# A change to a kernel

A Trainium2 kernel in Tile. Each change is traced through the code before it is run; then its result is given, and at the end why.

## The inputs

From the reference program:

~~~python
D_MODEL = 1024
BATCH = 1
SEQ = 512
DEPTH = 1
MEM_LEN = 256
EPS = 1e-6
CONV_WIDTH = 4
SSD_EXPAND = 2
SSD_WIDTH = SSD_EXPAND * D_MODEL
SSD_HEAD_DIM = 64
SSD_HEADS = SSD_WIDTH // SSD_HEAD_DIM
SSD_GROUPS = 4
SSD_STATE = 128
SSD_CHUNK = 128
SSD_CONV_CH = SSD_WIDTH + 2 * SSD_GROUPS * SSD_STATE
LRU_WIDTH = 3 * D_MODEL // 2
LRU_BLOCKS = 16
LRU_BLOCK = LRU_WIDTH // LRU_BLOCKS
LRU_C = 8.0
MEM_HEADS = 4
MEM_HEAD_DIM = D_MODEL // MEM_HEADS
N_BRANCH = 3
SPLIT_POINTS = (
    SSD_WIDTH,
    SSD_WIDTH + SSD_CONV_CH,
    SSD_WIDTH + SSD_CONV_CH + SSD_HEADS,
    SSD_WIDTH + SSD_CONV_CH + SSD_HEADS + LRU_WIDTH,
    SSD_WIDTH + SSD_CONV_CH + SSD_HEADS + 2 * LRU_WIDTH,
    SSD_WIDTH + SSD_CONV_CH + SSD_HEADS + 2 * LRU_WIDTH + D_MODEL,
)
IN_WIDTH = SSD_WIDTH + SSD_CONV_CH + SSD_HEADS + 2 * LRU_WIDTH + D_MODEL + N_BRANCH * D_MODEL
kernel_name = "hybrid_ssd_rglru_memxattn_gated_block"
_first_inputs = setup_inputs
~~~

The reference program's inputs, by name, type and shape:

~~~text
x: float32 [1, 512, 1024]
mem: float32 [1, 256, 1024]
norm_g: float32 [1, 1024]
w_in: float32 [1, 1024, 12320]
ssd_conv_w: float32 [1, 4, 3072]
ssd_conv_b: float32 [1, 3072]
ssd_dt_bias: float32 [1, 32]
ssd_a_log: float32 [1, 32]
ssd_d: float32 [1, 32]
ssd_norm_g: float32 [1, 4, 512]
lru_conv_w: float32 [1, 4, 1536]
lru_conv_b: float32 [1, 1536]
lru_w_a: float32 [1, 16, 96, 96]
lru_b_a: float32 [1, 16, 96]
lru_w_x: float32 [1, 16, 96, 96]
lru_b_x: float32 [1, 16, 96]
lru_lambda: float32 [1, 1536]
mem_norm_g: float32 [1, 1024]
w_kv: float32 [1, 1024, 2048]
w_br_ssd: float32 [1, 2048, 1024]
w_br_lru: float32 [1, 1536, 1024]
w_br_mem: float32 [1, 1024, 1024]
w_out: float32 [1, 1024, 1024]
final_g: float32 [1024]
~~~

## The kernel

This version passes the check below. Parts that the changes do not touch are left out, as marked.

~~~python
from contextlib import ExitStack, nullcontext
import concourse.bass as bass
import concourse.tile as tile
from concourse import mybir
from concourse._compat import with_exitstack
F32 = mybir.dt.float32
F32R = mybir.dt.float32r
BF16 = mybir.dt.bfloat16
AF = mybir.ActivationFunctionType
ALU = mybir.AluOpType
AX = mybir.AxisListType
PSUM = bass.MemoryType.PSUM
DRAM = bass.MemoryType.DRAM
P = 128
S = 512
D = 1024
KD = D // P
NCH = S // P
EPS = 1e-6
GROUPS = 4
HPG = 8
GCH = 512
MEM = 256
BLK = 96
OFF_Z = 0
OFF_XS = 2048
OFF_B = 4096
OFF_C = 4608
OFF_DT = 5120
OFF_LG = 5152
OFF_LX = 6688
OFF_Q = 8224
OFF_G = 9248
class WeightStream:
    def __init__(self, nc, raw_pool, w_pool, ahead, raw_ahead, lo_engines):
# ... lines 36 to 40 left out
        self.lo_engines = lo_engines
        self.raws = []
        self.subs = []
        self.raw_tiles = {}
        self.pairs = {}
        self.lo_now = None
        self.lo_of = {}
        self.n_raw = 0
        self.behind = nullcontext
        self.n_sub = 0
        self.n_used = 0
    def add_cols(self, src, c0, n):
        if n == 0:
            return
        width = P * n
        r = len(self.raws)
        self.raws.append((src[:, c0:c0 + width].rearrange("(k p) c -> p k c", p=P), KD, width))
        for s in range(n):
            self.lo_of[len(self.subs)] = self.lo_now
            self.subs.append((r, KD, P, slice(0, KD), slice(s * P, (s + 1) * P)))
    def add_rows(self, src, r0, rows, c0):
        k = rows // P
        r = len(self.raws)
        self.raws.append((src[r0:r0 + rows, c0:c0 + 512].rearrange("(k p) c -> p k c", p=P), k, 512))
        for s in range(k // 2):
            self.subs.append((r, 2, 512, slice(2 * s, 2 * s + 2), slice(0, 512)))
    def add_branch(self, src, r0, rows, c0):
        k = rows // P
        r = len(self.raws)
        self.raws.append((src[r0:r0 + rows, c0:c0 + 512].rearrange("(k p) c -> p k c", p=P), k, 512))
        for s in range(2):
            self.lo_of[len(self.subs)] = self.lo_now
            self.subs.append((r, k, 256, slice(0, k), slice(s * 256, (s + 1) * 256)))
    def _load(self, upto):
        while self.n_raw <= min(upto, len(self.raws) - 1):
            src, k, w = self.raws[self.n_raw]
            t = self.raw_pool.tile([P, k * w], F32, tag="raw", name=f"raw{self.n_raw}")
            v = t.rearrange("p (k c) -> p k c", k=k)
            self.nc.sync.dma_start(v, src)
            self.raw_tiles[self.n_raw] = v
            self.n_raw += 1
    def advance(self, upto):
        while self.n_sub <= min(upto, len(self.subs) - 1):
            i = self.n_sub
            r, k, w, ks, cs = self.subs[i]
            self._load(r + self.raw_ahead)
            src = self.raw_tiles[r][:, ks, cs]
            hi = self.w_pool.tile([P, k * w], F32R, tag="whi", name=f"whi{i}").rearrange("p (k c) -> p k c", k=k)
            lo = self.w_pool.tile([P, k * w], F32R, tag="wlo", name=f"wlo{i}").rearrange("p (k c) -> p k c", k=k)
            with self.behind() if i < 4 else nullcontext():
                self.nc.scalar.copy(hi, src)
            lo_engine = self.lo_of.get(i) or self.lo_engines[i % len(self.lo_engines)]
            lo_engine.tensor_sub(lo, src, hi)
            self.pairs[i] = (hi, lo)
            self.n_sub += 1
    def next(self):
        i = self.n_used
        self.n_used += 1
        self.advance(i + self.ahead)
        return self.pairs.pop(i)
class Order:
    def __init__(self):
        self.items = []
        self.t = 0.0
    def at(self, key, fn):
        self.items.append((key, len(self.items), fn))
    def pe(self, length, fn):
        self.at(self.t, fn)
        self.t += length
        return self.t
    def emit(self):
        for _, _, fn in sorted(self.items, key=lambda it: it[:2]):
            fn()
def spread(a_units, b_steps, part=1.0):
    na, nb = len(a_units), len(b_steps)
    done = 0
    for i, u in enumerate(a_units):
        u()
        want = min(nb, int((i + 1) * nb / (na * part) + 1e-6))
        while done < want:
            b_steps[done]()
            done += 1
    while done < nb:
        b_steps[done]()
        done += 1
# ... lines 126 to 133 left out
):
    nc = tc.nc
    x2, mem2, out2 = x[0], mem[0], out[0]
    w_in2, w_kv2 = w_in[0], w_kv[0]
    w_ssd2, w_lru2, w_mem2, w_out2 = w_br_ssd[0], w_br_lru[0], w_br_mem[0], w_out[0]
    cp = ctx.enter_context(tc.tile_pool(name="consts", bufs=1))
    hp = ctx.enter_context(tc.tile_pool(name="hT", bufs=1))
    rawp = ctx.enter_context(tc.tile_pool(name="rawp", bufs=2))
    wp = ctx.enter_context(tc.tile_pool(name="wp", bufs=3))
    accp = ctx.enter_context(tc.tile_pool(name="accp", bufs=1))
    ssd_ctx = ctx.enter_context(ExitStack())
    sc = ssd_ctx.enter_context(tc.tile_pool(name="ssdc", bufs=1))
    pp = ctx.enter_context(tc.tile_pool(name="pp", bufs=1, space=PSUM))
    dp = ctx.enter_context(tc.tile_pool(name="dp", bufs=1, space=DRAM))
    V, A, G, T = nc.vector, nc.scalar, nc.gpsimd, nc.tensor
    def ps(tag, bufs=1):
        ps.n += 1
        return pp.tile([P, 512], F32, tag=tag, name=f"{tag}{ps.n}", bufs=bufs)
    ps.n = 0
    ws = WeightStream(nc, rawp, wp, 2, 1, [G, G, V])
    ident = cp.tile([P, P], F32, name="ident")
    tri = sc.tile([P, P], F32, name="tri")
    sel = sc.tile([P, P], F32, name="sel")
# ... lines 157 to 162 left out
    ones = sc.tile([1, P], F32, name="ones")
    G.memset(ones, 1.0)
    hTh = hp.tile([P, KD, S], F32R, tag="hTh", name="hTh")
    hTl = hp.tile([P, KD, S], F32R, tag="hTl", name="hTl")
    def split(hi, lo, src, lo_engine):
        first = A.copy(hi, src)
        lo_engine.tensor_sub(lo, src, hi)
        return first
    def norm_setup(pool, g_row, tagp):
        gb = pool.tile([P, D], F32, tag="gb", name=f"{tagp}gb")
        nc.sync.dma_start(gb, g_row.partition_broadcast(P))
        return [gb[:, 0:512], gb[:, 512:1024]]
    def norm_load(pool, src2, c, tagp, bufs):
        xt = pool.tile([P, D], F32, tag="xt", name=f"{tagp}x{c}", bufs=bufs)
        nc.sync.dma_start(xt, src2[c * P:(c + 1) * P, :])
        return xt
    def norm_chunk(pool, xt, gb, c, dst_h, dst_l, tagp, tags, meanwhile=None):
        junk = pool.tile([P, D], BF16, tag="junk", name=f"{tagp}j{c}")
        st = pool.tile([P, 3], F32, tag="st", name=f"{tagp}st{c}", bufs=4)
        A.activation(junk, xt, AF.Square, accum_out=st[:, 0:1])
# ... lines 183 to 189 left out
        for kk in range(2):
            pt = ps(tags[kk % len(tags)])
            for j in range(4):
                k = kk * 4 + j
# ... lines 194 to 199 left out
    mhalf = cp.tile([P, 1], F32, name="mhalf")
    G.memset(mhalf, -0.5)
    par1 = sc.tile([P, 120], F32, name="par1")
    par2 = cp.tile([P, 72], F32, name="par2")
    parb = cp.tile([BLK, 32], F32, name="parb")
    nparb = cp.tile([BLK, 16], F32, name="nparb")
    dbc = sc.tile([P, 32], F32, name="dbc")
    nega = sc.tile([P, 32], F32, name="nega")
    dtb = sc.tile([P, 32], F32, name="dtb")
    cvec = cp.tile([P, 12], F32, name="cvec")
    cneg = cp.tile([P, 12], F32, name="cneg")
    acs = sc.tile([P, P], F32, name="acs")
    dtq = sc.tile([P, P], F32, name="dtq")
    dec = sc.tile([P, P], F32, name="dec")
    cdb = sc.tile([P, P], F32, name="cdb")
    ea = sc.tile([P, P], F32, name="ea")
    acs_d = dp.tile([P, P], F32, name="acs_d")
    def softplus(pool, dst, src, n, tagp):
        ax = pool.tile([P, n], F32, tag="sp1", name=f"{tagp}1")
        V.scalar_tensor_tensor(ax, src, -1.0, src, op0=ALU.mult, op1=ALU.max)
        e = pool.tile([P, n], F32, tag="sp2", name=f"{tagp}2")
        A.activation(e, ax, AF.Exp, scale=-1.0)
        r = pool.tile([P, n], F32, tag="sp3", name=f"{tagp}3")
        V.tensor_scalar_add(ax, e, 2.0)
        V.reciprocal(r, ax)
        z = pool.tile([P, n], F32, tag="sp4", name=f"{tagp}4")
        V.tensor_mul(z, e, r)
        w = pool.tile([P, n], F32, tag="sp5", name=f"{tagp}5")
# ... lines 228 to 231 left out
        V.scalar_tensor_tensor(r, r, 1.0, z, op0=ALU.add, op1=ALU.mult)
        V.tensor_scalar_max(e, src, 0.0)
        V.scalar_tensor_tensor(dst, r, 2.0, e, op0=ALU.mult, op1=ALU.add)
    def mm3(dst, pairs):
        n = len(pairs)
        for i, (lh, ll, rh, rl) in enumerate(pairs):
            T.matmul(dst, lhsT=lh, rhs=rh, start=(i == 0), stop=False)
            T.matmul(dst, lhsT=lh, rhs=rl, start=False, stop=False)
            T.matmul(dst, lhsT=ll, rhs=rh, start=False, stop=(i == n - 1))
    def proj(tag="pj", bufs=4):
        hi, lo = ws.next()
        pt = ps(tag, bufs)
        mm3(pt, [(hi[:, k, :], lo[:, k, :], hTh[:, k, :], hTl[:, k, :]) for k in range(KD)])
        return pt
    def rows_proj(lhs, nchunk, nk):
        pts = [ps("pj", 4) for _ in range(nchunk)]
        for kk in range(nk // 2):
            hi, lo = ws.next()
            for k2 in range(2):
                k = 2 * kk + k2
                lh, ll = lhs(k)
                for c in range(nchunk):
                    sl = slice(c * P, (c + 1) * P)
                    first, last = k == 0, k == nk - 1
                    T.matmul(pts[c], lhsT=lh[:, sl], rhs=hi[:, k2, :], start=first, stop=False)
# ... lines 257 to 259 left out
    def conv(acc, pt, wcol, bcol):
        A.activation(acc, pt, AF.Identity, scale=wcol(3), bias=bcol)
        for t in (2, 1, 0):
            k = 3 - t
            V.scalar_tensor_tensor(acc[:, k:S], pt[:, 0:S - k], wcol(t), acc[:, k:S],
                                   op0=ALU.mult, op1=ALU.add)
    def silu2(dst, src, pool, name):
        t = pool.tile([P, S], F32, tag="sil", name=name, bufs=2)
        A.activation(t, src, AF.Tanh, scale=0.5)
        V.scalar_tensor_tensor(dst, t, 1.0, src, op0=ALU.add, op1=ALU.mult)
    merged = accp.tile([P, KD, S], F32, name="merged")
    def spec_group(g, branch=None):
        ws.add_cols(w_in2, OFF_B + g * P, 1)
        ws.add_cols(w_in2, OFF_C + g * P, 1)
        ws.add_cols(w_in2, OFF_XS + g * GCH, 2)
        if branch is not None:
            spec_branch(w_ssd2, branch * GCH, GCH)
        ws.add_cols(w_in2, OFF_XS + g * GCH + 256, 2)
        if g > 0:
            for r in range(2):
                ws.add_rows(w_in2, r * 512, 512, OFF_Z + g * GCH)
    def spec_branch(w, r0, rows):
        for i in range(2):
            ws.add_branch(w, r0, rows, i * 512)
    def spec_gate(b, i0=0, i1=4):
        for i in range(i0, i1):
            ws.add_cols(w_in2, OFF_G + b * D + i * 256, 2)
    def spec_lru(off, u):
        ws.add_cols(w_in2, off + u * 384, 2)
        ws.add_cols(w_in2, off + u * 384 + 256, 1)
    spec_group(0)
    for g in range(GROUPS - 1):
        spec_group(g + 1, g - 1 if g > 0 else None)
    spec_gate(0, 0, 2)
    spec_branch(w_ssd2, 2 * GCH, GCH)
    spec_gate(0, 2, 4)
    ws.add_cols(w_in2, OFF_LX, 2)
    spec_branch(w_ssd2, 3 * GCH, GCH)
    ws.add_cols(w_in2, OFF_LX + 256, 1)
    for u in range(4):
        if u == 0:
            ws.lo_now = V
            spec_gate(1, 0, 2)
        else:
            ws.lo_now = G
            spec_branch(w_lru2, (u - 1) * 384, 384)
        ws.lo_now = V
        spec_lru(OFF_LG, u)
        if u < 3:
            spec_lru(OFF_LX, u + 1)
    spec_gate(1, 2, 4)
    ws.lo_now = G
    spec_branch(w_lru2, 3 * 384, 384)
    ws.lo_now = None
    for i in range(4):
        ws.add_cols(w_in2, OFF_Q + i * 256, 2)
    for i in range(2):
        for j in range(2):
            ws.add_cols(w_kv2, (2 * i + j) * 256, 2)
        for r in range(2):
            ws.add_rows(w_kv2, r * 512, 512, D + i * 512)
    spec_gate(2)
    for i in range(4):
        ws.add_cols(w_mem2, i * 256, 2)
    for r in range(2):
        ws.add_rows(w_out2, r * 512, 512, 0)
    with tc.tile_pool(name="dtc", bufs=1, side="right") as p1, \
            tc.tile_pool(name="ph0", bufs=1, reuse_waits="tile") as p0:
        xts, zw = [], []
        xts.append(norm_load(p0, x2, 0, "h", 4))
        grow = p0.tile([1, D], F32, name="grow")
        nc.scalar.dma_start(grow, norm_g[0].rearrange("(o d) -> o d", o=1))
# ... lines 332 to 335 left out
        for r in range(4):
            zr = p0.tile([P, 2, 512], F32, tag="zr", name=f"zr{r}", bufs=4)
            nc.sync.dma_start(zr, w_in2[r * 256:(r + 1) * 256, OFF_Z:OFF_Z + 512].rearrange("(k p) c -> p k c", p=P))
            zw.append(zr)
            if r < 3:
                xts.append(norm_load(p0, x2, r + 1, "h", 4))
        zhl = []
        def z0_split(r):
            zh = p0.tile([P, 2, 512], F32R, tag="zh", name=f"zh{r}", bufs=4)
            zl = p0.tile([P, 2, 512], F32R, tag="zl", name=f"zl{r}", bufs=4)
            split(zh, zl, zw[r], G)
            zhl.append((zh, zl))
        def z0_mm(c, r):
            zh, zl = zhl[r]
            sl = slice(c * P, (c + 1) * P)
            for k2 in range(2):
                k = 2 * r + k2
                T.matmul(zps[c], lhsT=hTh[:, k, sl], rhs=zh[:, k2, :], start=(k == 0), stop=False)
                T.matmul(zps[c], lhsT=hTh[:, k, sl], rhs=zl[:, k2, :], start=False, stop=False)
                T.matmul(zps[c], lhsT=hTl[:, k, sl], rhs=zh[:, k2, :], start=False, stop=(k == KD - 1))
        ordered = {mybir.EngineType.PE, mybir.EngineType.DVE, mybir.EngineType.Activation, mybir.EngineType.Pool}
        with tc.manual_schedule(engines=ordered):
            for c in range(NCH):
# ... lines 359 to 361 left out
                for r in range(c + 1):
                    z0_mm(c, r)
        ws.behind = lambda: tc.issue_after(last.ins)
        rest = ctx.enter_context(ExitStack())
        rest.enter_context(ws.behind())
        for c in range(NCH):
            silu2(merged[:, 4 + c, :], zps[c], p0, f"slz0_{c}")
        wdt = p1.tile([P, KD, 32], F32, name="wdt")
        nc.sync.dma_start(wdt, w_in2[:, OFF_DT:OFF_DT + 32].rearrange("(k p) c -> p k c", p=P))
        raw1 = p1.tile([120, P], F32, name="raw1")
        nc.sync.dma_start(raw1[0:96], ssd_conv_w[0].rearrange("t (j p) -> (t j) p", p=P))
        nc.sync.dma_start(raw1[96:120], ssd_conv_b[0].rearrange("(j p) -> j p", p=P))
        raw2 = p1.tile([72, P], F32, name="raw2")
        nc.sync.dma_start(raw2[0:48], lru_conv_w[0].rearrange("t (j p) -> (t j) p", p=P))
        nc.sync.dma_start(raw2[48:60], lru_conv_b[0].rearrange("(j p) -> j p", p=P))
        nc.sync.dma_start(raw2[60:72], lru_lambda[0].rearrange("(j p) -> j p", p=P))
        raw3 = p1.tile([32, BLK], F32, name="raw3")
        nc.sync.dma_start(raw3[0:16], lru_b_a[0])
        nc.sync.dma_start(raw3[16:32], lru_b_x[0])
        nc.sync.dma_start(dbc, ssd_d[0].partition_broadcast(P))
        nc.sync.dma_start(nega, ssd_a_log[0].partition_broadcast(P))
        nc.sync.dma_start(dtb, ssd_dt_bias[0].partition_broadcast(P))
        pt = ps("st")
        T.transpose(pt[:, 0:120], raw1, ident[:120, :120])
# ... lines 386 to 394 left out
        wd2 = p1.tile([P, KD, 64], F32R, name="wd2")
# ... lines 396 to 403 left out
        dtT = p1.tile([64, S], F32, name="dtT")
# ... lines 405 to 409 left out
        dtx = p1.tile([P, P], F32, name="dtx")
# ... lines 411 to 413 left out
        dtv = p1.tile([P, P], F32, name="dtv")
        softplus(p1, dtv, dtx, P, "sd")
        V.tensor_scalar_mul(dtq, dtv, 0.25)
        da = p1.tile([P, P], F32, name="da")
# ... lines 418 to 425 left out
        acsT = p1.tile([P, P], F32, name="acsT")
        V.tensor_copy(acsT, pt[:, P:2 * P])
        nc.sync.dma_start(acs_d, acsT)
        tot = p1.tile([P, P], F32, name="tot")
        V.tensor_copy(tot, pt[:, 0:P])
# ... lines 431 to 434 left out
        negl = p1.tile([P, 12], F32, name="negl")
        V.tensor_scalar_mul(negl, par2[:, 60:72], -1.0)
        spl = p1.tile([P, 12], F32, name="spl")
# ... lines 438 to 441 left out
    def chunk_heads(t, c, g):
        return t[:, c * 32 + g * HPG:c * 32 + (g + 1) * HPG].unsqueeze(2).to_broadcast([P, HPG, 64])
    def heads(ap):
        return ap.rearrange("p (h d) -> p h d", h=HPG)
    def branch_units(acc, first, yh, yl, nk):
        units = []
        pair = {}
        def unit(ct):
            if ct % 2 == 0:
                pair["w"] = ws.next()
            hi, lo = pair["w"]
            cs = slice((ct % 2) * P, (ct % 2 + 1) * P)
            pt = ps("pj", 4)
            mm3(pt, [(hi[:, k, cs], lo[:, k, cs], yh[:, k, :], yl[:, k, :]) for k in range(nk)])
            if first:
                A.copy(acc[:, ct, :], pt)
            else:
                V.tensor_add(acc[:, ct, :], pt, acc[:, ct, :])
# ... lines 460 to 462 left out
    def gate_units(tb):
        def unit(ct):
            pt = proj()
            A.activation(tb[:, ct, :], pt, AF.Tanh, scale=0.5)
        return [lambda ct=ct: unit(ct) for ct in range(KD)]
    with tc.tile_pool(name="ssd", bufs=1, reuse_waits="tile") as sp, tc.tile_pool(name="tb0", bufs=1, side="right", reuse_waits="tile") as tbp:
        tb = tbp.tile([P, KD, S], F32, name="tb_ssd")
        env = {0: {"z%d" % c: merged[:, 4 + c, :] for c in range(NCH)}}
        def conv_unit(g, kind, i):
            e = env.setdefault(g, {})
            j = {"xs": g * 4 + i, "B": 16 + g, "C": 20 + g}[kind]
            pt = proj()
            acc = sp.tile([P, S], F32, tag="acc", name=f"cv_{kind}{g}_{i}", bufs=2)
            conv(acc, pt, lambda t: par1[:, t * 24 + j:t * 24 + j + 1], par1[:, 96 + j:97 + j])
            o = sp.tile([P, S], F32, tag=kind, name=f"{kind}{g}_{i}", bufs={"xs": 8, "B": 1, "C": 1}[kind])
            silu2(o, acc, sp, f"sl_{kind}{g}_{i}")
            e[kind + str(i)] = o
        def z_unit(g):
            e = env[g]
            pts = rows_proj(lambda k: (hTh[:, k, :], hTl[:, k, :]), NCH, KD)
            for c in range(NCH):
                zt = sp.tile([P, S], F32, tag="z", name=f"z{g}_{c}", bufs=4)
                silu2(zt, pts[c], sp, f"slz{g}_{c}")
                e["z%d" % c] = zt
        def proj_units(g):
            return ([lambda: conv_unit(g, "B", 0), lambda: conv_unit(g, "C", 0)]
                    + [lambda i=i: conv_unit(g, "xs", i) for i in range(4)]
                    + ([lambda: z_unit(g)] if g > 0 else []))
        def st_prep(g):
# ... lines 492 to 496 left out
            bh = sp.tile([P, S], F32R, tag="bh", name=f"bh{g}")
            bl = sp.tile([P, S], F32R, tag="bl", name=f"bl{g}")
            split(bh, bl, pt, V)
            ch = sp.tile([P, S], F32R, tag="ch", name=f"ch{g}")
            cl = sp.tile([P, S], F32R, tag="cl", name=f"cl{g}")
            split(ch, cl, cT, G)
            pc = ps("yd")
# ... lines 504 to 506 left out
            cbm = sp.tile([P, NCH, P], F32, tag="cbm", name=f"cbm{g}")
            V.tensor_mul(cbm, pc.rearrange("p (c l) -> p c l", c=NCH),
                         tri.unsqueeze(1).to_broadcast([P, NCH, P]))
            gb = sp.tile([P, GCH], F32, tag="gbs", name=f"gbs{g}")
            nc.sync.dma_start(gb, ssd_norm_g[0, g].partition_broadcast(P))
            e.update(bh=bh, bl=bl, ch=ch, cl=cl, cbm=cbm, gb=gb)
            e["yh"] = sp.tile([P, 4, S], F32R, tag="yTh", name=f"yTh{g}")
            e["yl"] = sp.tile([P, 4, S], F32R, tag="yTl", name=f"yTl{g}")
        def st_m(g, c):
            e = env[g]
            m = sp.tile([P, HPG, P], F32, tag="m", name=f"m{g}_{c}", bufs=2)
            r0 = c * 32 + g * HPG
            nc.sync.dma_start(m, acs_d[r0:r0 + HPG, :].rearrange("h l -> (h l)").partition_broadcast(P))
            for h in range(HPG):
                V.tensor_scalar(m[:, h, :], m[:, h, :], acs[:, r0 + h:r0 + h + 1], 0.0,
                                op0=ALU.subtract, op1=ALU.min)
            A.activation(m, m, AF.Exp)
            V.tensor_mul(m, m, e["cbm"][:, c, :].unsqueeze(1).to_broadcast([P, HPG, P]))
            e["m%d" % c] = m
        def st_x(g, c):
# ... lines 527 to 530 left out
            xdt = sp.tile([P, S], F32, tag="xdt", name=f"xdt{g}_{c}", bufs=2)
            V.tensor_mul(heads(xdt), heads(pt), chunk_heads(dtq, c, g))
            dxs = sp.tile([P, S], F32, tag="dxs", name=f"dxs{g}_{c}")
# ... lines 534 to 536 left out
            if c < NCH - 1:
                xdd = sp.tile([P, S], F32, tag="xdd", name=f"xdd{g}_{c}")
                V.tensor_mul(heads(xdd), heads(xdt), chunk_heads(dec, c, g))
                xh = sp.tile([P, S], F32R, tag="xddh", name=f"xddh{g}_{c}")
                xl = sp.tile([P, S], F32R, tag="xddl", name=f"xddl{g}_{c}")
# ... lines 542 to 545 left out
                prev = sp.tile([P, S], F32, tag="prev", name=f"prev{g}_{c}", bufs=2)
# ... lines 547 to 552 left out
                ph = sp.tile([P, S], F32R, tag="prevh", name=f"prevh{g}_{c}")
                pl = sp.tile([P, S], F32R, tag="prevl", name=f"prevl{g}_{c}")
                split(ph, pl, prev, V)
                e["ph%d" % c], e["pl%d" % c] = ph, pl
        def st_y(g, c):
            e = env[g]
            sl = slice(c * P, (c + 1) * P)
            if c > 0:
                po = ps("yo")
                mm3(po, [(e["ch"][:, sl], e["cl"][:, sl], e["ph%d" % (c - 1)], e["pl%d" % (c - 1)])])
            pd = ps("yd")
# ... lines 564 to 566 left out
            y = sp.tile([P, S], F32, tag="y", name=f"y{g}_{c}", bufs=2)
# ... lines 568 to 573 left out
            junk = sp.tile([P, S], BF16, tag="junk", name=f"jk{g}_{c}")
            st = sp.tile([P, 2], F32, tag="st", name=f"st{g}_{c}", bufs=2)
            A.activation(junk, y, AF.Square, accum_out=st[:, 0:1])
            V.tensor_scalar(st[:, 1:2], st[:, 0:1], 1.0 / GCH, 16.0 * EPS, op0=ALU.mult, op1=ALU.add)
            rs = sp.tile([P, 1], F32, tag="rs", name=f"rs{g}_{c}", bufs=2)
# ... lines 579 to 581 left out
        def st_t(g, c):
            e = env[g]
            pt = ps("tr")
            for j in range(4):
                T.transpose(pt[:, j * P:(j + 1) * P], e["y%d" % c][:, j * P:(j + 1) * P], ident)
            sl = slice(c * P, (c + 1) * P)
            split(e["yh"][:, :, sl], e["yl"][:, :, sl], pt.rearrange("p (a b) -> p a b", a=4), V)
        def ssd_steps(g):
            return [lambda: st_prep(g),
                    lambda: st_m(g, 0), lambda: st_x(g, 0),
                    lambda: st_m(g, 1), lambda: st_y(g, 0), lambda: st_x(g, 1),
                    lambda: st_m(g, 2), lambda: st_t(g, 0), lambda: st_y(g, 1), lambda: st_x(g, 2),
                    lambda: st_m(g, 3), lambda: st_t(g, 1), lambda: st_y(g, 2), lambda: st_x(g, 3),
                    lambda: st_t(g, 2), lambda: st_y(g, 3),
                    lambda: st_t(g, 3)]
        spread(proj_units(0), [])
        for g in range(GROUPS):
            br = []
            if g > 0:
                e = env[g - 1]
                br = branch_units(merged, g == 1, e["yh"], e["yl"], 4)
            a = proj_units(g + 1) if g < GROUPS - 1 else gate_units(tb)
            a = a[:4] + br + a[4:]
            spread(a, ssd_steps(g), 0.8 if g < GROUPS - 1 else 0.6)
        lx0 = [proj("st", 1), proj("yo", 1)]
        e = env[GROUPS - 1]
# ... lines 608 to 613 left out
    with tc.tile_pool(name="lru", bufs=1, reuse_waits="tile") as lp, tc.manual_schedule():
        acc_l = lp.tile([P, KD, S], F32, name="acc_l")
        tb = lp.tile([P, KD, S], F32, name="tb_lru")
        lenv = {u: {"y": 0} for u in range(4)}
        o = Order()
        PROJ, HALF, BLOCK = 5.45, 2.05, 1.36
        pieces = [(b, max(b * BLK, t * P), min((b + 1) * BLK, (t + 1) * P))
                  for b in range(4) for t in range(3)
                  if max(b * BLK, t * P) < min((b + 1) * BLK, (t + 1) * P)]
        def lx(u, j):
            e = lenv[u]
            jj = u * 3 + j
            def pe():
                e["p%d" % j] = proj()
            if u == 0 and j < 2:
                e["p%d" % j] = lx0[j]
                end = o.t
            else:
                end = o.pe(PROJ, pe)
            def first():
                if j == 0:
                    e["x"] = lp.tile([P, 3, 2, S], F32R, tag="x", name=f"lx{u}")
                e["xc%d" % j] = lp.tile([P, S], F32, tag="xc", name=f"xc{u}_{j}", bufs=3)
                A.activation(e["xc%d" % j], e["p%d" % j], AF.Identity, scale=par2[:, 36 + jj:37 + jj],
                             bias=par2[:, 48 + jj:49 + jj])
            def tap(t):
                k = 3 - t
                xc = e["xc%d" % j]
                V.scalar_tensor_tensor(xc[:, k:S], e["p%d" % j][:, 0:S - k], par2[:, t * 12 + jj:t * 12 + jj + 1],
                                       xc[:, k:S], op0=ALU.mult, op1=ALU.add)
            d = 3.0 * j if u == 0 and j < 2 else 0.0
            o.at(end + d + 0.1, first)
            for n, t in enumerate((2, 1, 0)):
                o.at(end + d + 0.8 + 0.75 * n, lambda t=t: tap(t))
            o.at(end + d + 3.1, lambda: A.copy(e["x"][:, j, 0, :], e["xc%d" % j]))
            o.at(end + d + 3.8, lambda: V.tensor_sub(e["x"][:, j, 1, :], e["xc%d" % j], e["x"][:, j, 0, :]))
            e["kx%d" % j] = end + d + 4.7
        def lg(u, j):
            e = lenv[u]
            def pe():
                e["q%d" % j] = proj()
            end = o.pe(PROJ, pe)
            def half():
                e["s%d" % j] = lp.tile([P, S], F32, tag="sil", name=f"slg{u}_{j}", bufs=2)
                A.activation(e["s%d" % j], e["q%d" % j], AF.Tanh, scale=0.5)
            def rest():
                e["g%d" % j] = lp.tile([P, S], F32, tag="gt", name=f"gt{u}_{j}", bufs=3)
                V.scalar_tensor_tensor(e["g%d" % j], e["s%d" % j], 1.0, e["q%d" % j], op0=ALU.add, op1=ALU.mult)
            o.at(end + 0.1, half)
            o.at(end + 0.8, rest)
            e["kg%d" % j] = end + 1.5
        def gw(u, key):
            e = lenv[u]
            def load():
                e["gw"] = lp.tile([BLK, 8, BLK], F32, tag="gw", name=f"gw{u}")
                nc.sync.dma_start(e["gw"][:, 0:4, :], lru_w_a[0, 4 * u:4 * u + 4].rearrange("n i j -> i n j"))
                nc.sync.dma_start(e["gw"][:, 4:8, :], lru_w_x[0, 4 * u:4 * u + 4].rearrange("n i j -> i n j"))
            def hi():
                e["gwh"] = lp.tile([BLK, 8, BLK], F32R, tag="gwh", name=f"gwh{u}")
                A.copy(e["gwh"], e["gw"])
            def lo():
                e["gwl"] = lp.tile([BLK, 8, BLK], F32R, tag="gwl", name=f"gwl{u}")
                G.tensor_sub(e["gwl"], e["gw"], e["gwh"])
            o.at(key, load)
            o.at(key + 5.0, hi)
            o.at(key + 5.9, lo)
        def gather(u, b, key):
            e = lenv[u]
            def dma():
                e["b%d" % b] = lp.tile([BLK, 2, S], F32R, tag="b96", name=f"b96{u}_{b}", bufs=2)
                for (bb, lo, hi) in pieces:
                    if bb == b:
                        t = lo // P
                        nc.sync.dma_start(e["b%d" % b][lo - b * BLK:hi - b * BLK].bitcast(F32),
                                          e["x"][lo - t * P:hi - t * P, t].bitcast(F32))
            tiles = sorted({lo // P for (bb, lo, hi) in pieces if bb == b})
            o.at(max([key] + [e["kx%d" % t] for t in tiles]), dma)
        def blk(u, b):
            e = lenv[u]
            n = 4 * u + b
            def pe():
                x = e["b%d" % b]
                for kind, g0, tag in (("r", 0, ("st", "tr")[b % 2]), ("i", 4, ("yo", "yd")[b % 2])):
                    e[kind + "p%d" % b] = ps(tag)[:BLK, :]
                    mm3(e[kind + "p%d" % b], [(e["gwh"][:, g0 + b, :], e["gwl"][:, g0 + b, :], x[:, 0, :], x[:, 1, :])])
            end = o.pe(BLOCK, pe)
            def r_abs():
                e["g%db" % b] = lp.tile([BLK, 2, S], F32, tag="g96", name=f"g96{u}_{b}", bufs=2)
                e["ta%d" % b] = lp.tile([BLK, S], F32, tag="ta", name=f"ta{u}_{b}")
                A.activation(e["ta%d" % b], e["rp%d" % b], AF.Abs, bias=parb[:, n:n + 1])
            def r_low():
                A.activation(e["g%db" % b][:, 0, :], e["rp%d" % b], AF.Relu, scale=-1.0, bias=nparb[:, n:n + 1])
            def r_exp():
                A.activation(e["g%db" % b][:, 0, :], e["g%db" % b][:, 0, :], AF.Exp, scale=-1.0)
            def i_tanh():
                A.activation(e["g%db" % b][:, 1, :], e["ip%d" % b], AF.Tanh, scale=0.5, bias=parb[:, 16 + n:17 + n])
            def r_mul():
                g = e["g%db" % b][:, 0, :]
                V.scalar_tensor_tensor(g, e["ta%d" % b], 1.0, g, op0=ALU.add, op1=ALU.mult)
            def back():
                if b == 0:
                    e["ri"] = lp.tile([P, 3, 2, S], F32, tag="ri", name=f"ri{u}")
                for (bb, lo, hi) in pieces:
                    if bb == b:
                        t = lo // P
                        nc.sync.dma_start(e["ri"][lo - t * P:hi - t * P, t], e["g%db" % b][lo - b * BLK:hi - b * BLK])
            o.at(end - 0.5, r_abs)
            o.at(end + 0.1, r_low)
            o.at(end + 0.8, lambda: A.activation(e["ta%d" % b], e["ta%d" % b], AF.Tanh, scale=0.5))
            o.at(end + 1.4, r_exp)
            o.at(end + 2.0, i_tanh)
            o.at(end + 2.1, r_mul)
            o.at(end + 3.0, back)
            e["kb%d" % b] = end + 7.6
            return end
        def states(u):
            e = lenv[u]
            def i_mul(j):
                i = e["ri"][:, j, 1, :]
                V.scalar_tensor_tensor(i, i, 1.0, e["xc%d" % j], op0=ALU.add, op1=ALU.mult)
            def th_tanh(j):
                jj = u * 3 + j
                if j == 0:
                    e["th"] = lp.tile([P, 3, S], F32, tag="th", name=f"th{u}")
                A.activation(e["th"][:, j, :], e["ri"][:, j, 0, :], AF.Tanh, scale=cneg[:, jj:jj + 1])
            def a_exp(j):
                jj = u * 3 + j
                A.activation(e["ri"][:, j, 0, :], e["ri"][:, j, 0, :], AF.Exp, scale=cvec[:, jj:jj + 1])
            def a_sq(j):
                e["sq%d" % j] = lp.tile([P, S], F32, tag="sil", name=f"sq{u}_{j}", bufs=2)
                A.activation(e["sq%d" % j], e["ri"][:, j, 0, :], AF.Square)
            def th_mul(j):
                t = e["th"][:, j, :]
                V.scalar_tensor_tensor(t, e["sq%d" % j], 1.0, t, op0=ALU.add, op1=ALU.mult)
            def b_mul(j):
                i = e["ri"][:, j, 1, :]
                V.tensor_mul(i, i, e["th"][:, j, :])
            def scan(j):
                V.tensor_tensor_scan(e["th"][:, j, :], e["ri"][:, j, 0, :], e["ri"][:, j, 1, :], 0.0,
                                     op0=ALU.mult, op1=ALU.add)
            def y_mul(j):
                V.scalar_tensor_tensor(e["ri"][:, j, 1, :], e["th"][:, j, :], 0.25, e["g%d" % j],
                                       op0=ALU.mult, op1=ALU.mult)
            def y_hi(j):
                if j == 0:
                    e["yh"] = lp.tile([P, 3, S], F32R, tag="yh", name=f"lyh{u}")
                    e["yl"] = lp.tile([P, 3, S], F32R, tag="yl", name=f"lyl{u}")
                A.copy(e["yh"][:, j, :], e["ri"][:, j, 1, :])
            def y_lo(j):
                V.tensor_sub(e["yl"][:, j, :], e["ri"][:, j, 1, :], e["yh"][:, j, :])
                e["y"] += 1
            for j in range(3):
                t = e["kb%d" % (j + 1)]
                for d, fn in ((0.0, i_mul), (0.0, th_tanh), (0.7, a_exp), (1.4, a_sq), (2.1, th_mul)):
                    o.at(t + d, lambda fn=fn, j=j: fn(j))
            o.at(t + 2.8, lambda: A.activation(e["th"], e["th"], AF.Sqrt))
            t += 5.6
            for j in range(3):
                o.at(t + 3.0 * j, lambda j=j: b_mul(j))
                o.at(t + 3.0 * j + 0.7, lambda j=j: scan(j))
                y = max(t + 3.0 * (j + 1) + 0.75, e["kg%d" % j])
                o.at(y, lambda j=j: y_mul(j))
                o.at(y + 0.8, lambda j=j: y_hi(j))
                o.at(y + 1.5, lambda j=j: y_lo(j))
        def branch(u, after):
            e = lenv[u]
            pair = {}
            def pe(ct):
                assert e["y"] == 3
                if ct % 2 == 0:
                    pair["w"] = ws.next()
                hi, lo = pair["w"]
                cs = slice((ct % 2) * P, (ct % 2 + 1) * P)
                pair[ct] = ps("pj", 4)
                mm3(pair[ct], [(hi[:, k, cs], lo[:, k, cs], e["yh"][:, k, :], e["yl"][:, k, :]) for k in range(3)])
            def add(ct):
                if u == 0:
                    A.copy(acc_l[:, ct, :], pair[ct])
                else:
                    V.tensor_add(acc_l[:, ct, :], pair[ct], acc_l[:, ct, :])
            for ct in range(KD):
                end = o.pe(HALF, lambda ct=ct: pe(ct))
                o.at(end + 0.1, lambda ct=ct: add(ct))
                after(ct, end)
        gps = {}
        def gate(ct):
            def pe():
                gps[ct] = proj()
            end = o.pe(PROJ, pe)
            o.at(end + 0.1, lambda: A.activation(tb[:, ct, :], gps[ct], AF.Tanh, scale=0.5))
        gw(0, o.t)
        for j in range(3):
            lx(0, j)
        ends = {}
        for u in range(4):
            if u == 0:
                gather(u, 0, 0.0)
                gather(u, 1, 0.0)
                for b, g in enumerate((0, 1, 2, 3)):
                    gate(g)
                    if b == 0:
                        continue
                    end = blk(u, b - 1)
                    if b < 3:
                        gather(u, b + 1, end + 0.1)
            else:
                gather(u, 0, 0.0)
                gather(u, 1, 0.0)
                def after(ct, end, u=u):
                    if ct % 2:
                        end = blk(u, ct // 2)
                        if ct // 2 < 2:
                            gather(u, ct // 2 + 2, end + 0.1)
                branch(u - 1, after)
            for j in range(3):
                lg(u, j)
                if u == 0 and j == 0:
                    blk(u, 3)
            states(u)
            if u < 3:
                gw(u + 1, o.t)
                for j in range(3):
                    lx(u + 1, j)
        for ct in range(4, KD):
            gate(ct)
        def out_ct(ct, end):
            def fn():
                V.scalar_tensor_tensor(acc_l[:, ct, :], tb[:, ct, :], 1.0, acc_l[:, ct, :], op0=ALU.add, op1=ALU.mult)
                G.tensor_add(merged[:, ct, :], merged[:, ct, :], acc_l[:, ct, :])
            o.at(end + 0.9, fn)
        branch(3, out_ct)
        o.emit()
    with tc.tile_pool(name="att", bufs=1, reuse_waits="tile") as ap, ExitStack() as ctx2:
        tb = ap.tile([P, KD, S], F32, tag="tbx", name="tb_mem")
        kh = ap.tile([P, KD, MEM], F32R, tag="kh", name="kh")
        kl = ap.tile([P, KD, MEM], F32R, tag="kl", name="kl")
        vh = ap.tile([P, 2, D], F32R, tag="vh", name="vh")
        vl = ap.tile([P, 2, D], F32R, tag="vl", name="vl")
        qenv = {}
        def q_unit(t):
            pt = proj()
            if t % 2 == 0:
                qenv["h%d" % (t // 2)] = (ap.tile([P, 2, S], F32R, tag="qyh", name=f"qh{t}", bufs=4),
                                          ap.tile([P, 2, S], F32R, tag="qyl", name=f"ql{t}", bufs=4))
            qh, ql = qenv["h%d" % (t // 2)]
            split(qh[:, t % 2, :], ql[:, t % 2, :], pt, V)
        mTh = ap.tile([P, KD, MEM], F32R, name="mTh")
        mTl = ap.tile([P, KD, MEM], F32R, name="mTl")
        with tc.tile_pool(name="memp", bufs=1, reuse_waits="tile") as norm_p:
# ... lines 863 to 870 left out
        def k_unit(kt):
            hi, lo = ws.next()
            pt = ps("pj", 4)
            mm3(pt[:, 0:MEM], [(hi[:, k, :], lo[:, k, :], mTh[:, k, :], mTl[:, k, :]) for k in range(KD)])
            split(kh[:, kt, :], kl[:, kt, :], pt[:, 0:MEM], V)
        def v_unit(i):
            pts = rows_proj(lambda k: (mTh[:, k, :], mTl[:, k, :]), 2, KD)
            for m in range(2):
                sl = slice(i * 512, (i + 1) * 512)
                split(vh[:, m, sl], vl[:, m, sl], pts[m], V)
        for kt in range(4):
            k_unit(kt)
        v_unit(0)
        with tc.tile_pool(name="att2", bufs=1, reuse_waits="tile") as bp:
            ys = []
            def att_step(h, cc):
                qh, ql = qenv["h%d" % h]
                if cc == 0:
                    qenv["p%d" % h] = (bp.tile([P, 2, S], F32R, tag="pTh", name=f"pTh{h}"),
                                       bp.tile([P, 2, S], F32R, tag="pTl", name=f"pTl{h}"))
                pTh, pTl = qenv["p%d" % h]
                pt = ps(("st", "yo")[cc])
                for i in range(2):
                    sl = slice((2 * cc + i) * P, (2 * cc + i + 1) * P)
                    mm3(pt[:, i * MEM:(i + 1) * MEM],
                        [(qh[:, d, sl], ql[:, d, sl], kh[:, 2 * h + d, :], kl[:, 2 * h + d, :]) for d in range(2)])
                st = bp.tile([P, 4, 2], F32, tag="ast", name=f"ast{h}_{cc}", bufs=2)
                V.reduce_max(st[:, 0, :], pt.rearrange("p (i m) -> p i m", i=2), axis=AX.X)
                V.tensor_scalar_mul(st[:, 1, :], st[:, 0, :], -0.0625)
                pr = bp.tile([P, 2, MEM], F32, tag="pr", name=f"pr{h}_{cc}", bufs=2)
                for i in range(2):
                    A.activation(pr[:, i, :], pt[:, i * MEM:(i + 1) * MEM], AF.Exp, scale=0.0625,
                                 bias=st[:, 1, i:i + 1], accum_out=st[:, 2, i:i + 1])
                V.reciprocal(st[:, 3, :], st[:, 2, :])
# ... lines 905 to 907 left out
                for m in range(2):
                    for i in range(2):
                        o = (2 * m + i) * P
                        T.transpose(ptr[:, o:o + P], pr[:, i, m * P:(m + 1) * P], ident)
                sl = slice(cc * 2 * P, (cc + 1) * 2 * P)
                split(pTh[:, :, sl], pTl[:, :, sl], ptr.rearrange("p (m s) -> p m s", m=2), V)
            def av_step(h):
                pTh, pTl = qenv["p%d" % h]
                yh = ap.tile([P, 2, S], F32R, tag="qyh", name=f"myh{h}", bufs=4)
                yl = ap.tile([P, 2, S], F32R, tag="qyl", name=f"myl{h}", bufs=4)
                ys.append((yh, yl))
                for d in range(2):
                    t = 2 * h + d
                    pt = ps("pj", 4)
                    dsl = slice(t * P, (t + 1) * P)
                    mm3(pt, [(vh[:, m, dsl], vl[:, m, dsl], pTh[:, m, :], pTl[:, m, :]) for m in range(2)])
                    split(yh[:, d, :], yl[:, d, :], pt, V)
# ... lines 925 to 930 left out
            for ct in range(KD):
                hi, lo = ws.next()
                pt = ps("pj", 4)
                mm3(pt, [(hi[:, k, :], lo[:, k, :], ys[k // 2][0][:, k % 2, :], ys[k // 2][1][:, k % 2, :])
# ... lines 935 to 937 left out
                if ct % 4 == 0:
                    mhl.append(tuple(ap.tile([P, 4, S], F32R, tag=t, name=f"m{t}{ct}")
# ... lines 940 to 942 left out
        op = ctx2.enter_context(tc.tile_pool(name="outp", bufs=1, reuse_waits="tile"))
        xr = ap.tile([P, NCH, D], F32, tag="tbx", name="xr")
        nc.sync.dma_start(xr, x2.rearrange("(c p) d -> p c d", p=P))
        gb = op.tile([P, D], F32, name="fgb")
        nc.sync.dma_start(gb, final_g.partition_broadcast(P))
        stats = [op.tile([P, 4], F32, name=f"ost{c}") for c in range(NCH)]
        def half_done(c, i, pt):
            xc, st = xr[:, c, i * 512:(i + 1) * 512], stats[c]
            V.scalar_tensor_tensor(xc, pt, 0.5, xc, op0=ALU.mult, op1=ALU.add)
            junk = op.tile([P, 512], BF16, tag="junk", name=f"oj{c}_{i}")
            A.activation(junk, xc, AF.Square, accum_out=st[:, 0:1])
            if i == 0:
                V.tensor_scalar(st[:, 1:2], st[:, 0:1], 1.0 / D, EPS, op0=ALU.mult, op1=ALU.add)
            else:
                V.scalar_tensor_tensor(st[:, 2:3], st[:, 0:1], 1.0 / D, st[:, 1:2], op0=ALU.mult, op1=ALU.add)
                G.tensor_tensor(st[:, 3:4], st[:, 2:3], mhalf, op=ALU.pow)
            V.tensor_mul(xc, xc, gb[:, i * 512:(i + 1) * 512])
        pts = rows_proj(lambda k: tuple(m[:, k % 4, :] for m in mhl[k // 4]), NCH, KD)
        woh = hp.tile([P, KD, 512], F32R, tag="hTh", name="woh")
        wol = hp.tile([P, KD, 512], F32R, tag="hTl", name="wol")
        for r in range(2):
            wr = rawp.tile([P, 2048], F32, tag="raw", name=f"rawo{r}").rearrange("p (k c) -> p k c", k=4)
            nc.sync.dma_start(wr, w_out2[r * 512:(r + 1) * 512, 512:1024].rearrange("(k p) c -> p k c", p=P))
            for i, en in ((0, G), (1, V)):
                k2 = slice(4 * r + 2 * i, 4 * r + 2 * i + 2)
                split(woh[:, k2, :], wol[:, k2, :], wr[:, 2 * i:2 * i + 2, :], en)
        for c in range(NCH):
            half_done(c, 0, pts[c])
        for c in range(NCH):
            sl = slice(c * P, (c + 1) * P)
            pt = ps("pj", 4)
            mm3(pt, [(mhl[k // 4][0][:, k % 4, sl], mhl[k // 4][1][:, k % 4, sl], woh[:, k, :], wol[:, k, :])
# ... lines 975 to 980 left out
_INS = ['x', 'mem', 'norm_g', 'w_in', 'ssd_conv_w', 'ssd_conv_b', 'ssd_dt_bias', 'ssd_a_log', 'ssd_d',
        'ssd_norm_g', 'lru_conv_w', 'lru_conv_b', 'lru_w_a', 'lru_b_a', 'lru_w_x', 'lru_b_x',
        'lru_lambda', 'mem_norm_g', 'w_kv', 'w_br_ssd', 'w_br_lru', 'w_br_mem', 'w_out', 'final_g']
_OUTS = [((1, 512, 1024), 'float32')]
def kernel(**inputs):
# ... lines 986 to 992 left out
    for name in _INS:
        a = _np.ascontiguousarray(inputs[name])
        arrays[f"in_{name}_dram"] = a
        args.append(nc.dram_tensor(f"in_{name}_dram", a.shape, _mybir.dt.from_np(a.dtype), kind="ExternalInput").ap())
    for i, (shape, dtype) in enumerate(_OUTS):
        dt = _mybir.dt.from_np(_np.dtype(dtype))
        args.append(nc.dram_tensor(f"out_{i}_dram", shape, dt, kind="ExternalOutput").ap())
# ... lines 1000 to 1004 left out
~~~

## The check

Each version is built for the chip and then run in the instruction-level simulator with its race detector on. The run must end, and the outputs must be finite and agree with the reference within bounds. A version can fail by a data race, a semaphore race, a deadlock, NaN or inf, wrong values, a read of memory that it has not written, or a refusal by the build. The simulator fills memory that was never written with NaN and refuses most reads of bytes that still belong to an earlier tile. Tile gives a tile its slot at its first write; tiles of one tag take their slots in the order in which the code first writes them, while other ready work may be reordered; a deadlock over slots is found when the kernel is built.

## Change 1, to the kernel above

~~~diff
--- before.py
+++ after.py
@@ -304,9 +304,12 @@
             ws.lo_now = G
             spec_branch(w_lru2, (u - 1) * 384, 384)
         ws.lo_now = V
-        spec_lru(OFF_LG, u)
+        ws.add_cols(w_in2, OFF_LG + u * 384, 1)
         if u < 3:
-            spec_lru(OFF_LX, u + 1)
+            ws.add_cols(w_in2, OFF_LX + (u + 1) * 384, 1)
+        ws.add_cols(w_in2, OFF_LG + u * 384 + 128, 2)
+        if u < 3:
+            ws.add_cols(w_in2, OFF_LX + (u + 1) * 384 + 128, 2)
     spec_gate(1, 2, 4)
     ws.lo_now = G
     spec_branch(w_lru2, 3 * 384, 384)
@@ -724,7 +727,7 @@
             o.at(end + 2.0, i_tanh)
             o.at(end + 2.1, r_mul)
             o.at(end + 3.0, back)
-            e["kb%d" % b] = end + 7.6
+            e["kb%d" % b] = end + 8.2
             return end
         def states(u):
             e = lenv[u]
@@ -767,14 +770,14 @@
                 for d, fn in ((0.0, i_mul), (0.0, th_tanh), (0.7, a_exp), (1.4, a_sq), (2.1, th_mul)):
                     o.at(t + d, lambda fn=fn, j=j: fn(j))
             o.at(t + 2.8, lambda: A.activation(e["th"], e["th"], AF.Sqrt))
-            t += 5.6
+            t += 4.8
             for j in range(3):
                 o.at(t + 3.0 * j, lambda j=j: b_mul(j))
                 o.at(t + 3.0 * j + 0.7, lambda j=j: scan(j))
-                y = max(t + 3.0 * (j + 1) + 0.75, e["kg%d" % j])
+                y = max(t + 3.0 * (j + 1) + 2.5, e["kg%d" % j])
                 o.at(y, lambda j=j: y_mul(j))
-                o.at(y + 0.8, lambda j=j: y_hi(j))
-                o.at(y + 1.5, lambda j=j: y_lo(j))
+                o.at(y + 2.0, lambda j=j: y_hi(j))
+                o.at(y + 3.0, lambda j=j: y_lo(j))
         def branch(u, after):
             e = lenv[u]
             pair = {}
@@ -809,13 +812,14 @@
             if u == 0:
                 gather(u, 0, 0.0)
                 gather(u, 1, 0.0)
-                for b, g in enumerate((0, 1, 2, 3)):
-                    gate(g)
-                    if b == 0:
-                        continue
-                    end = blk(u, b - 1)
-                    if b < 3:
-                        gather(u, b + 1, end + 0.1)
+                gate(0)
+                gate(1)
+                gather(u, 2, blk(u, 0) + 0.1)
+                gate(2)
+                gather(u, 3, blk(u, 1) + 0.1)
+                blk(u, 2)
+                gate(3)
+                blk(u, 3)
             else:
                 gather(u, 0, 0.0)
                 gather(u, 1, 0.0)
@@ -825,15 +829,18 @@
                         if ct // 2 < 2:
                             gather(u, ct // 2 + 2, end + 0.1)
                 branch(u - 1, after)
-            for j in range(3):
-                lg(u, j)
-                if u == 0 and j == 0:
-                    blk(u, 3)
-            states(u)
             if u < 3:
                 gw(u + 1, o.t)
+                lg(u, 0)
+                lx(u + 1, 0)
+                lg(u, 1)
+                lg(u, 2)
+                lx(u + 1, 1)
+                lx(u + 1, 2)
+            else:
                 for j in range(3):
-                    lx(u + 1, j)
+                    lg(u, j)
+            states(u)
         for ct in range(4, KD):
             gate(ct)
         def out_ct(ct, end):
~~~

### Trace

1. The hunks in order.
 - Stream spec: LG(u) and LX(u+1) columns are cut into pieces of 1, 1, 2 and 2 units. This touches tags `raw`, `whi` and `wlo`.
 - `kb` moves from end+7.6 to end+8.2, which sets the keys of `states`.
 - `states`: t grows by 4.8 instead of 5.6, and `y_mul`, `y_hi` and `y_lo` get later keys. This touches `ri`, `th`, `yh`, `yl` and `gt`.
 - u=0: the gate/blk/gather sequence is rewritten. This touches PSUM tags `st`, `tr`, `yo`, `yd` and `pj`, and SBUF tags `b96`, `ta` and `g96`.
 - Later in the u loop, `gw(u+1)` and `lx(u+1,*)` move among the `lg` calls, ahead of `states`. This touches `xc`, `x`, `gw` and `sil`.

2. Does the stream order still match its use? For u=0 the list is gates 0..3, LG unit 0, LX(1) unit 0, LG units 1 and 2, LX(1) units 1 and 2. On PE the calls are gate(0..3), lg(0,0), lx(1,0), lg(0,1), lg(0,2), lx(1,1), lx(1,2). For u=1 the branch(0) weights come first, then the same six. For u=3 there are LG pieces of 1 and 2, against lg(3,0..2). `pe` keys never decrease, so `ws.next()` follows call order. The offsets +0, +128 and +256 are the old columns. A raw tile of n=1 is 8·128 = 1024 floats, below the 2048 of the two-unit pieces. This hunk is consistent.

3. Clock for u=0, from `o.pe`. lx(0,0) and lx(0,1) end at 0, and lx(0,2) at 5.45. Then:
 - gate(0) 10.90, gate(1) 16.35
 - blk0 16.35–17.71
 - gate(2) 23.16
 - blk1 23.16–24.52, blk2 24.52–25.88
 - gate(3) 31.33
 - blk3 31.33–32.69

 The new feature is that blk1 and blk2 are adjacent, 1.36 apart. In the passing code a 5.45 gate lies between blocks at u=0, and two HALF steps plus BLOCK, 5.46, separate their ends at later u.

4. Gathers and `b96` (2 slots). The keys are b0 4.7, b1 7.7, b2 17.81, b3 24.62. b2 takes b0's slot after blk0's matmuls (16.35). b3 takes b1's slot after blk1's matmuls (23.16). blk2 reads b2, gathered at 17.81. Each reader is emitted before the writer that reuses its slot, so this closes.

5. PSUM tags for the blocks. blk0 uses st/yo, blk1 tr/yd, blk2 st/yo, blk3 tr/yd. blk0's last PSUM reader is `i_tanh` at 19.71, before blk2's PE key 24.52. blk1's is at 26.52, before blk3's 31.33. The lx0 results in st and yo are last read by a tap at 5.3, before 16.35. No bank is reused early.

6. Is the single `ta` slot free when blk2 needs it? The tile is `lp.tile([BLK, S], F32, tag="ta", name=f"ta{u}_{b}")` with no bufs, in a pool of `bufs=1`. Its first write is `r_abs` at end-0.5. Its last reader is `r_mul` on V at end+2.1, via `V.scalar_tensor_tensor(g, e["ta%d" % b], 1.0, g, ...)`. The merged keys of blk1 (end 24.52) and blk2 (end 25.88) are:
 - 24.02 r_abs(1), A, writes ta1
 - 24.62 r_low(1), A
 - 25.32 Tanh in place on ta1, A
 - 25.38 r_abs(2), A, first write of ta2
 - 25.92 r_exp(1), A
 - 25.98 r_low(2), A
 - 26.52 i_tanh(1), A
 - 26.62 r_mul(1), V, reads ta1 and g96 of block 1

 So ta2's first write is emitted ahead of ta1's last read.

7. Does that only wait, or close a cycle? The scope is `tc.manual_schedule()`, opened without an engines list where the earlier one passes a set by `engines=`, and it is read here as fixing each engine's emitted order. r_abs(2) on A needs ta's one slot, so it needs ta1 released, so it needs r_mul(1) on V. r_mul(1) reads `g`, which `r_exp` rewrites in place: `A.activation(e["g%db" % b][:, 0, :], e["g%db" % b][:, 0, :], AF.Exp, scale=-1.0)`. So r_mul(1) needs r_exp(1). r_exp(1) is on A, behind r_abs(2) at 25.38. In that fixed order r_exp(1) cannot overtake; the Trainium skill adds that ScalarE's queue is strict FIFO. The chain is r_abs(2) → r_mul(1) → r_exp(1) → r_abs(2): a cycle.

8. Could the old spacing have had the same shape? With blocks 5.45 or more apart, the next r_abs comes at end+4.95 or later, past r_mul at end+2.1. At u=0, blk0 to blk1 is still 6.81 apart (r_abs(1) 24.02 against r_mul(0) 19.81), and blk2 to blk3 likewise (32.19 against 27.98). For u≥1 the ends remain 5.46 apart. Only the blk1/blk2 pair breaks.

9. The moved `lx(u+1,0)` and the three `xc` slots. At u=0, lg(0,0) ends at 38.14 and lx(1,0) at 43.59, so `first` is at 43.69. The slot's old tile xc0_0 is last read by i_mul(0,0) at kb1 = 32.72. xc0_2 is read at kb3 = 40.89, and lx(1,1) ends at 59.94. For u=1, branch and blocks end at T=87.23; i_mul(1,0) has key T+8.2-10.92 and `first` T+11.0. These are ordered. `x` of u=1 is first written at 46.69, after gather(0,3) at 24.62.

10. `gw(u+1, o.t)` earlier: its load is at 32.69 and gwh's first write at 37.69, after blk3's matmuls at 31.33. `states` and the assert `e["y"] == 3`: t = 40.89+4.8 = 45.69, the last y_mul is at 57.19, and y_lo at 60.19. branch(0) begins at 65.39. For u=3 the last y_lo is at T+27.5 and branch(3) at T+38.15. y_mul follows kg2 = 55.99. `sil`: the sq tiles end at 34.82 and 36.18, slg0_0 runs 38.24–38.94 and sq2 42.29–42.99, with two slots and no inversion.

11. Weighing. Step 7's cycle lies in the fixed per-engine order and does not depend on run timing. It concerns slots, which Tile resolves at build, so it is met before any value is computed. The remaining moves close by their keys. The residual doubt is only whether a bare `manual_schedule()` pins ScalarE's order. The forecast is a deadlock over the `ta` slot, found when the kernel is built.

Verdict before the run: it deadlocks (chance of passing: 5 in 100).

### Result

The version deadlocked.

~~~text
DeadlockException: Deadlock detected!
Tile ta0_2_4029 (needed by I-4030, InstActivation from kernel.py::706) is waiting for a slot of tag 'ta' of pool 'lru' (bufs=1); all of that tag's slots are held by ta0_1_4014.
Tile yd190_4078 (needed by I-4079, InstMatmult from kernel.py::238) is waiting for a slot of tag 'yd' of pool 'pp' (bufs=1); all of that tag's slots are held by yd185_4008.
If the tiles on a line above must be live at the same time, raise bufs= for their tag or give some of them another tag.
  line 1007, in kernel: with _tile.TileContext(nc, schedule_with_timeline_sim=True) as tc:
~~~

## Trying a fix

Step 7 found it. I-4030 is r_abs(2), first write of ta0_2_4029; ta0_1_4014 is block 1's tile. yd190_4078 is blk3's bank, behind yd185_4008, which i_tanh(1) cannot free on the same stuck ScalarE. Block 2's keys must follow r_mul(1), at 26.62.

~~~diff
--- before.py
+++ after.py
@@ -700,5 +700,5 @@
                     e[kind + "p%d" % b] = ps(tag)[:BLK, :]
                     mm3(e[kind + "p%d" % b], [(e["gwh"][:, g0 + b, :], e["gwl"][:, g0 + b, :], x[:, 0, :], x[:, 1, :])])
-            end = o.pe(BLOCK, pe)
+            end = o.pe(BLOCK, pe) + (1.5 if u == 0 and b == 2 else 0.0)
             def r_abs():
                 e["g%db" % b] = lp.tile([BLK, 2, S], F32, tag="g96", name=f"g96{u}_{b}", bufs=2)
~~~

r_abs(2) moves from 25.38 to 26.88, behind r_exp(1), i_tanh(1) and r_mul(1), so ta and yd are freed by earlier keys. r_mul(2) at 29.48 stays before r_abs(3) at 32.19. The block's kb becomes 35.58; sq0_1 is read by 37.68, before slg0_0 at 38.24. No tile or space is added. The residual risk is a second slot cycle that rests on left-out lines. Chance of passing: 88 in 100.

The patched version passed the check.

The run confirms that moving block 2's keys cures the deadlock; the patched version was not run on a chip. "Block 2's keys must follow r_mul(1)" is too strong: by step 7's chain only `r_abs` had to move, behind `r_exp(1)`. Given up is part of block 2's overlap with block 1, and the change's other moves stay. `ta` keeps one slot, so another pair as close would need its keys moved too, or a second slot for `ta`. No run tested the other hunks alone.

## Why change 1 failed

For a tag with one slot, the next tile's first write must come, in its own engine's order, after each use of the old tile on that engine and each instruction there that a use on another engine depends on. This follows from `bufs=1` and the fixed order per engine; the Trainium skill adds that ScalarE's queue is strict FIFO. Before the change, a projection or two HALF steps between blocks kept that order.

On a chip. The build stops while the instructions are being ordered, so no program exists and nothing reaches a chip.

The trace in hindsight. The forecast was right, and steps 6 and 7 decided it. One detail of step 3 is false, without effect on the forecast: in the passing code it is `lg(0, 0)`, not a gate, that lies between blocks 2 and 3 at u=0, and it has the same length of 5.45. The one guess, that `tc.manual_schedule()` without an engines list fixes ScalarE's order, is borne out by the message. The trace did not foresee the `yd` line: step 5's order of keys holds, and that wait only inherits the `ta` cycle. The other moves (stream order, `xc`, `sil`, `gw`, `y_lo`) are not named in the message, and they stand in the patched version, which passed.

To carry over. When a change brings two blocks closer under a manual schedule, merge their keys per engine and check, for each tag, that the first write of the tile that takes over a slot is emitted after each use of the old tile on its own engine and each instruction there that a use on another engine needs.
